# A change to a kernel

A Trainium2 kernel in raw Bass. Each change is traced through the code before it is run; then its result is given, and at the end why.

## The inputs

From the reference program:

~~~python
D_MODEL = 1024
BATCH = 1
SEQ = 512
DEPTH = 1
DEC_BATCH = 8
DEC_SEQ = 4
PAST_LEN = 256
PAGE_SIZE = 128
PLE_DIM = 256
D_FF = 2816
GLA_HEADS = 4
GLA_DK = 64
GLA_DV = 128
GLA_RANK = 16
GLA_GATE_TEMP = 16.0
GLA_CHUNK = 64
SB_HEADS = 8
SB_DH = 64
SB_QBLOCK = 128
SB_BIAS_INIT = -8.0
EPS = 1e-6
GLA_QK_W = GLA_HEADS * GLA_DK
GLA_V_W = GLA_HEADS * GLA_DV
SB_W = SB_HEADS * SB_DH
MIX_WIDTH = GLA_V_W + SB_W
IN_SIZES = (GLA_QK_W, GLA_QK_W, GLA_V_W, GLA_V_W, GLA_RANK, SB_W, SB_W, SB_W)
IN_WIDTH = 2 * GLA_QK_W + 2 * GLA_V_W + GLA_RANK + 3 * SB_W
kernel_name = 'hymba_gla_stickbreak_macaron_decoder_step'
_drawn_inputs = setup_inputs
def setup_inputs(seed: int = 0) -> dict:
    key = jax.random.key(seed)
    ks = jax.random.split(key, 40)
    n_pages = PAST_LEN // PAGE_SIZE
    used = DEC_BATCH * n_pages
    n_pool = used + used // 4
    def nrm(k, shape, scale=1.0):
        return jax.random.normal(k, shape, jnp.float32) * scale
    def gain(k, n):
        return 1.0 + nrm(k, (DEPTH, n), 0.05)
    page_table = jax.random.permutation(ks[0], n_pool)[:used].reshape(DEC_BATCH, n_pages).astype(jnp.int32)
    return {
        'x_prompt': nrm(ks[1], (BATCH, SEQ, D_MODEL)),
        'x_sample': nrm(ks[2], (DEC_BATCH, DEC_SEQ, D_MODEL)),
        'cache_sb_k': nrm(ks[3], (DEPTH, n_pool, PAGE_SIZE, SB_HEADS, SB_DH)),
        'cache_sb_v': nrm(ks[4], (DEPTH, n_pool, PAGE_SIZE, SB_HEADS, SB_DH)),
        'state_gla': nrm(ks[5], (DEPTH, DEC_BATCH, GLA_HEADS, GLA_DK, GLA_DV)),
        'page_table': page_table,
        'p_prompt': nrm(ks[6], (DEPTH, BATCH, SEQ, PLE_DIM)),
        'p_sample': nrm(ks[7], (DEPTH, DEC_BATCH, DEC_SEQ, PLE_DIM)),
        'f1_pre': gain(ks[8], D_MODEL),
        'f1_in': nrm(ks[9], (DEPTH, D_MODEL, 2 * D_FF), D_MODEL ** -0.5),
        'f1_out': nrm(ks[10], (DEPTH, D_FF, D_MODEL), D_FF ** -0.5),
        'f1_post': gain(ks[11], D_MODEL),
        'mix_pre': gain(ks[12], D_MODEL),
        'w_in': nrm(ks[13], (DEPTH, D_MODEL, IN_WIDTH), D_MODEL ** -0.5),
        'gate_w': nrm(ks[14], (DEPTH, GLA_RANK, GLA_QK_W), GLA_RANK ** -0.5),
        'gate_b': nrm(ks[15], (DEPTH, GLA_QK_W), 0.1),
        'gla_norm': gain(ks[16], GLA_DV),
        'sb_norm': gain(ks[17], SB_DH),
        'sb_bias': SB_BIAS_INIT + nrm(ks[28], (DEPTH, SB_HEADS), 0.1),
        'w_out': nrm(ks[18], (DEPTH, MIX_WIDTH, D_MODEL), MIX_WIDTH ** -0.5),
        'mix_post': gain(ks[19], D_MODEL),
        'f2_pre': gain(ks[20], D_MODEL),
        'f2_in': nrm(ks[21], (DEPTH, D_MODEL, 2 * D_FF), D_MODEL ** -0.5),
        'f2_out': nrm(ks[22], (DEPTH, D_FF, D_MODEL), D_FF ** -0.5),
        'f2_post': gain(ks[23], D_MODEL),
        'ple_pre': gain(ks[24], D_MODEL),
        'ple_w_gate': nrm(ks[25], (DEPTH, D_MODEL, D_MODEL), D_MODEL ** -0.5),
        'ple_w_up': nrm(ks[26], (DEPTH, PLE_DIM, D_MODEL), PLE_DIM ** -0.5),
        'ple_post': gain(ks[27], D_MODEL),
    }
def setup_inputs(seed=0):
    import zlib
    import numpy as np
    out = dict(_drawn_inputs(seed))
    spreads = {}
    factors = {'gla_norm': 3.476,
     'sb_bias': 8.0,
     'f2_pre': 2.957,
     'f2_post': 4.226,
     'ple_pre': 19.1,
     'ple_post': 3.482}
    for name, (base, spread) in spreads.items():
        noise = np.random.default_rng([zlib.crc32(name.encode()), seed]).standard_normal(out[name].shape)
        drawn = base * np.exp(spread * noise) if base else spread * noise
        out[name] = __import__('jax').numpy.asarray(drawn.astype(out[name].dtype))
    for name, factor in factors.items():
        out[name] = (out[name] * factor).astype(out[name].dtype)
    return out
~~~

## The kernel

This version passes the check below. Parts that the changes do not touch are left out, as marked.

~~~python
from contextlib import ExitStack
import concourse.bass as bass
from concourse import mybir
F32 = mybir.dt.float32
F32R = mybir.dt.float32r
I32 = mybir.dt.int32
U32 = mybir.dt.uint32
ALU = mybir.AluOpType
ACT = mybir.ActivationFunctionType
P = 128
D_MODEL = 1024
SEQ = 512
DEC_BATCH = 8
DEC_SEQ = 4
N_SAMPLE = DEC_BATCH * DEC_SEQ
T = SEQ + N_SAMPLE
HALF = T // 2
KD = D_MODEL // P
# ... lines 19 to 21 left out
GLA_HEADS, GLA_DK, GLA_DV, GLA_RANK = 4, 64, 128, 16
# ... lines 23 to 26 left out
GROUPS = (12, 10)
G_MAX = max(GROUPS)
SLOT = 8 * 256
# ... lines 30 to 32 left out
VEC = {"f1_pre": 0, "f1_post": 8, "mix_pre": 16, "mix_post": 24, "f2_pre": 32, "f2_post": 40,
       "ple_pre": 48, "ple_post": 56, "gate_b": 64, "gla_norm": 66, "sb_norm": 67}
N_VEC = 68
GQ, GK, GG, SQ, SK, SV, GV = 0, 2, 4, 8, 12, 16, 20
# ... lines 37 to 40 left out
class Step:
    def __init__(self, c, i=0):
        self.c, self.i = c, i
        self.n = c + 2 * i
    def parity(self, base):
        return (base + self.c) % 2
    def half(self, base):
        return (base + self.c) // 2 + self.i
def steps(eng, first, end, body):
    pairs = (end - first) // 2
    if pairs > 1:
        with eng.Fori(0, pairs) as i:
            body(Step(first, i))
            body(Step(first + 1, i))
    elif pairs:
        body(Step(first))
        body(Step(first + 1))
    if (end - first) % 2:
        body(Step(end - 1))
def plan():
    at, w, t = {}, 0, 0
# ... lines 62 to 71 left out
        at[name] = (w, t)
# ... lines 73 to 77 left out
def build(nc, a, o):
    at = plan()
# ... lines 80 to 89 left out
    with ctx:
# ... lines 91 to 98 left out
        with nc.sbuf_tensor("w_hi", [P, 2, SLOT], F32R) as w_hi, nc.sbuf_tensor("w_lo", [P, 2, SLOT], F32R) as w_lo:
# ... lines 100 to 120 left out
        sum_sq = sb("sum_sq", [P, T])
# ... lines 122 to 125 left out
        with nc.sbuf_tensor("p_hi", [P, 2, T], F32R) as p_hi, nc.sbuf_tensor("p_lo", [P, 2, T], F32R) as p_lo:
            pass
        with nc.sbuf_tensor("w_extra", [P, 3 * 1280], F32R) as w_extra:
            pass
        extra = sb("extra", [P, 3 * 1280])
        with nc.sbuf_tensor("a_hi", [P, KD, T], F32R) as a_hi, nc.sbuf_tensor("a_lo", [P, KD, T], F32R) as a_lo:
# ... lines 132 to 139 left out
        with nc.sbuf_tensor("h_hi", [P, G_MAX, T], F32R) as h_hi, nc.sbuf_tensor("h_lo", [P, G_MAX, T], F32R) as h_lo:
            pass
        with nc.sbuf_tensor("proj", [P, 24, 2, HALF], F32) as proj:
            pass
        with nc.sbuf_tensor("p_raw", [P, 2, T], F32) as p_raw, nc.sbuf_tensor("e", [P, KD, 2, HALF], F32) as e:
# ... lines 145 to 221 left out
        sig = {n: sem(n) for n in names}
# ... lines 223 to 226 left out
        W0 = {n: v[0] for n, v in at.items()}
        T0 = {n: v[1] for n, v in at.items()}
        SQ_BASE = {0: 0, 1: 8, 3: 15, 5: 21, 7: 28}
        SUMMED = {0: 8, 1: 7, 3: 6, 5: 7, 7: 6}
        A_BASE = [0, 8, 24, 32, 48]
        sum_quad = {0: (T0["f1_up0"] + 1) % 2, 1: (T0["f1_down1"] + KD - 1) % 2, 2: T0["in"] % 2,
                    3: T0["f2_up0"] % 2, 4: T0["f2_up0"] % 2, 5: (T0["f2_down1"] + KD - 1) % 2, 6: T0["gate"] % 2,
                    7: T0["end"] % 2}
        EDGES = {0: "in", 1: "f2_up0", 2: "gate"}
        LAST = {0: ("f1_down1", KD - 1), 1: ("out", 3), 2: ("f2_down1", KD - 1), 3: ("gate", 3)}
        def slot_pair(w):
            return w_hi[:, w % 2, :], w_lo[:, w % 2, :]
        h_flat = [t_[:].rearrange("p k t -> p (k t)") for t_ in (h_hi, h_lo)]
        PLACED = {W0["in"] + 2: (w_extra[:, 2560:2688], w_extra[:, 2688:2816]),
# ... lines 241 to 253 stand in the diff
        def banks(quad, first, n):
            return PS[:, 4 * quad + first:4 * quad + first + n, 0:HALF]
        def full(eng, t, quad_free=None):
            eng.wait_ge(sig["psum_full"], t + 1)
        def ticket(st, name):
            base = T0[name]
            return base + st.n, st.parity(base), st.half(base)
        def embed_ticket(s_):
            return T0["embed"] + s_ - 1 if s_ else T0["embed_first"]
# ... lines 263 to 267 left out
        def _(sp):
# ... lines 269 to 273 left out
            def up(name, g0):
                def parts(st, slot):
                    src = a[f"{name}_in"][bass.ds(g0 + st.n, 1)].rearrange("a p n -> p (a n)")
                    return [(raw[:, slot, c * 1024:(c + 1) * 1024], src[:, c * 1024:(c + 1) * 1024]) for c in range(2)]
                return parts
# ... lines 279 to 289 left out
            def stage(name, n, parts, first=0):
                w0 = W0[name]
                steps(sp, first, n, lambda st: load(w0 + st.n, st.parity(w0), parts(st, st.parity(w0))))
# ... lines 293 to 364 left out
        def _(pe):
# ... lines 366 to 372 left out
            def dense(quad, pair, tiles, n_k, rhs, ready=None, width=P, only=None):
                stride = tiles * width
                for k in range(n_k):
                    if ready:
                        ready(k)
                    for c in range(tiles) if only is None else (only,):
                        cols = slice(k * stride + c * width, k * stride + (c + 1) * width)
                        for n, (wt, act) in enumerate(((pair[0], rhs[0]), (pair[0], rhs[1]), (pair[1], rhs[0]))):
                            for half in range(2):
                                last = mm(PS[0:width, 4 * quad + 2 * c + half, 0:HALF], wt[:, cols],
                                          act[:, k, half * HALF:(half + 1) * HALF],
                                          start=(k == 0 and n == 0), stop=(k == n_k - 1 and n == 2))
                return last
            def dense_half(quad, pair, tiles, k, n_k, rhs, half, width=P):
                stride, tok = tiles * width, slice(half * HALF, (half + 1) * HALF)
# ... lines 388 to 400 left out
            def post_sum(j, half):
                quad, tok, summed = sum_quad[j], slice(half * HALF, (half + 1) * HALF), SUMMED[j]
                pe.wait_ge(sig["sq_used"], SQ_BASE[j] + summed)
                for k in range(summed - 1, KD):
                    if k == summed:
                        pe.wait_ge(sig["edge_sq"], 2 * (j // 2) + half + 1)
                    squares = sum_sq if k < summed else sq[:, k % 2, :]
                    last = mm(PS[:, 4 * quad + 2 + half, 0:HALF], ones[:], squares[:, tok],
                              start=(k < summed), stop=(k == KD - 1))
                last.then_inc(sig["sum_full"], 1)
            def pre_sum(j, half):
                quad, at_ = sum_quad[j], half * HALF
                pe.wait_ge(sig["pre_ready"], j - 2 + half + 1)
                mm(PS[:, 4 * quad + half, HALF:512], ones[:], sum_sq[:, at_:at_ + TAIL], start=True, stop=True)
                mm(PS[:, 4 * quad + 2 + half, HALF:2 * HALF - TAIL], ones[:], sum_sq[:, at_ + TAIL:at_ + HALF],
                   start=True, stop=True).then_inc(sig["sum_full"], 1)
            def edge_last(b, rhs, n_k, tiles, ready=None):
# ... lines 418 to 422 left out
                for half in range(2):
                    for k in range(n_k):
# ... lines 425 to 427 left out
                        if half and k == (4 if tiles == 1 else 2):
                            if tiles == 2:
                                open_t(t + 1)
                            post_sum(2 * b + 1, 0)
                    last.then_inc(sig["psum_full" if half else "half_full"], 1)
            def edge_first(b, stage_no, sums=True):
                name = EDGES[b]
                both = [(ticket(Step(c), name), placed(name, Step(c))) for c in range(2)]
                weights(W0[name] + 1)
                for (t, quad, use), pair in both:
                    open_ticket(t, quad, use)
                for half in range(2):
                    for k in range(KD):
                        pe.wait_ge(sig["a_lo_ready"], A_BASE[stage_no] + 8 * half + k + 1)
                        for (t, quad, use), pair in both:
# ... lines 443 to 454 stand in the diff
                tiles = 2 if width == P else 1
                weights(W0[name] + 2)
                for half in range(2):
                    if half:
                        open_ticket(t, quad, use)
                    else:
# ... lines 461 to 476 stand in the diff
                open_ticket(t, quad, use)
                dense(quad, placed("f1_up0", st), 2, KD, A, ready).then_inc(sig["psum_full"], 1)
                st = Step(1)
                t, quad, use = ticket(st, "f1_up0")
                weights(W0["f1_up0"] + 1)
                open_ticket(t, quad, use)
                dense(quad, placed("f1_up0", st), 2, KD, A, only=0)
                first_sum()
                pe.wait_ge(sig["sum_free"], 1)
                dense(quad, placed("f1_up0", st), 2, KD, A, only=1).then_inc(sig["psum_full"], 1)
            A = (a_hi, a_lo)
            H = (h_hi, h_lo)
            def a_tiles(stage_no):
                def ready(k):
                    if stage_no == 0 and k in (0, 2):
                        pe.wait_ge(sig["first_lo"], k // 2 + 1)
                    elif stage_no == 0 and k == KD // 2:
                        weights(0)
                    pe.wait_ge(sig["a_lo_ready"], A_BASE[stage_no] + k + 1)
                return ready
            def h_tiles(first):
                return lambda k: pe.wait_ge(sig["h_lo_ready"], first + k + 1)
            def embed(s_):
# ... lines 500 to 503 left out
                pe.wait_ge(sig["p_lo_ready"], 1)
                open_t(t)
                for k in range(2):
                    for c in range(2):
                        for n, (wt, act) in enumerate(((w_hi, p_hi), (w_hi, p_lo), (w_lo, p_hi))):
# ... lines 509 to 513 left out
                    if k == 0 and s_ == 0:
                        post_sum(5, 1)
                last.then_inc(sig["psum_full"], 1)
# ... lines 517 to 523 stand in the diff
            product("f1_up0", GROUPS[0], 2, KD, A, first=2)
            ffn("f1", 0, 0)
            edge_first(0, 1)
            edge_second(0, width=GLA_RANK)
            def rest_tile(n):
                st = Step(n)
                t, quad, use = ticket(st, "rest")
                weights(W0["rest"] + n)
                open_ticket(t, quad, use)
                dense(quad, placed("rest", st), 1, KD, A).then_inc(sig["psum_full"], 1)
# ... lines 534 to 563 left out
            def level(g):
# ... lines 565 to 583 left out
                for c in range(N_CH):
                    tok = slice(c * P, (c + 1) * P)
# ... lines 586 to 789 left out
            for i in range(KD):
                t = T0["merge"] + i
                open_t(t)
                pe.wait_ge(sig["m_sq"], i + 1)
                for half in range(2):
# ... lines 795 to 801 stand in the diff
            product("f2_up0", GROUPS[0], 2, KD, A, first=3)
            ffn("f2", 2, F_TILES)
            for s_ in range(4):
                embed(s_)
            edge_first(2, 4, sums=False)
            edge_second(2)
            edge_last(3, A, KD, 2)
            post_sum(7, 1)
        up_base = {"f1_up0": 0, "f1_up1": GROUPS[0], "f2_up0": F_TILES, "f2_up1": F_TILES + GROUPS[0]}
        h_slot = lambda name: 0
        @block.scalar
        def _(act):
            fn = nc.scalar.activation
            def split_into(pair, nxt, name, width):
                w0 = W0[name]
                slot = nxt.parity(w0)
                act.wait_ge(raw_in[slot], 32 * (nxt.half(w0) + slot))
                fn(pair[0][:, 0:width], raw[:, slot, 0:width], ACT.Copy).then_inc(sig["split_hi"], 1)
            def split(st, name, t):
                nxt = Step(st.c + 1, st.i)
                if t is not None:
                    act.wait_ge(sig["psum_full"], t)
                split_into(slot_pair(W0[name] + nxt.c), nxt, name, widths[W0[name] + nxt.c])
            def split_edge(name, c, t):
                st = Step(c)
                act.wait_ge(sig["psum_full"], t)
                split_into(placed(name, st), st, name, widths[W0[name] + c])
            def norm(j, half=None):
                quad, n = sum_quad[j], 2 * j + (half or 0) if j else 1
                act.wait_ge(sig["sum_full"], n)
                if half is None:
                    r = rstd[:, 0]
                    ins = fn(r, banks(quad, 2, 2), ACT.Ln, bias=eps[:], scale=1.0 / D_MODEL)
                else:
                    r = rstd[:, j % 2, half, :]
                    if j % 2:
                        ins = fn(r, half_bank(quad, 1, half), ACT.Ln, bias=eps[:], scale=1.0 / D_MODEL)
                    else:
                        fn(r[:, 0:TAIL], PS[:, 4 * quad + half, HALF:512], ACT.Ln, bias=eps[:], scale=1.0 / D_MODEL)
                        ins = fn(r[:, TAIL:HALF], PS[:, 4 * quad + 2 + half, HALF:2 * HALF - TAIL], ACT.Ln, bias=eps[:],
# ... lines 842 to 850 left out
            def edge_squares(b, half):
# ... lines 852 to 854 left out
                tok = slice(half * HALF, (half + 1) * HALF)
# ... lines 856 to 860 left out
                if SUMMED[j] == KD - 1:
                    ins = fn(sq[:, 1, tok], y[:, KD - 1, half, :], ACT.Square)
                else:
                    ins = fn(sq[:, :, tok], y[:, KD - 2:KD, half, :], ACT.Square)
                ins.then_inc(sig["edge_sq"], 1)
            def edge(b, name, between=None):
# ... lines 867 to 870 left out
                for half in range(2):
                    for k in range(KD):
                        act.wait_ge(sig["x_ready"], 16 * b + 8 * half + k + 1)
                        xt = x[:, k, half, :]
# ... lines 875 to 886 stand in the diff
                    split(st, name, t)
                    body(st, t, quad, use)
                if not first:
                    one(Step(0))
                    first = 1
                if end is None:
                    steps(act, first, n - 1, one)
                    one(Step(n - 1))
                else:
                    steps(act, first, end, one)
            def up(name):
                base = up_base[name]
                h0 = base % F_TILES
                def body(st, t, quad, use):
                    n = base + st.n
                    act.wait_ge(sig["g_ready"], n + 1)
                    fn(gs, gs, ACT.Silu).then_inc(sig["silu_ready"], 1)
                    act.wait_ge(sig["h_raw"], n + 1)
                    fn(h_hi[:, bass.ds(st.n, 1), :].rearrange("p a t -> p (a t)"), flat(us),
                       ACT.Copy).then_inc(sig["h_hi_ready"], 1)
                return body
            def down0(st, t, quad, use):
                full(act, t)
                act.wait_ge(sig["sq_used"], 8)
                fn(y[:, bass.ds(st.n, 1)].rearrange("p k a t -> p (k a) t"), banks(quad, 0, 2),
                   ACT.Copy).then_inc(psum_free[quad], 1)
            def down1(j):
                def body(st, t, quad, use):
                    act.wait_ge(psum_free[quad], use + 1)
                    n = SQ_BASE[j] + st.n
                    act.wait_ge(sig["sq_used"], n - 1)
                    fn(sq[:, st.parity(0), :], y[:, bass.ds(st.n, 1)].rearrange("p k a t -> p (k a t)"),
                       ACT.Square).then_inc(sig["sq_ready"], 1)
                return body
            def ffn(name, b, after):
                j = 2 * b + 1
                stage(f"{name}_down0", KD, down0)
# ... lines 924 to 938 stand in the diff
                act.dma_start(raw[:, 0, c0:c1], a["f1_in"][0][:, c0:c1]).then_inc(landed, 16)
            act.wait_ge(sig["vec_in"], 16)
            for k in range(KD):
                act.wait_ge(sig[f"x_in{k}"], 16)
                c = VEC["f1_pre"] + k
                fn(a_hi[:, k, :], flat(x[:, k]), ACT.Copy, scale=vec[:, c:c + 1]).then_inc(sig["a_hi_ready"], 1)
                if k < 3:
                    c0, c1, landed = FIRST[k]
                    act.wait_ge(landed, 16)
                    fn(w_hi[:, 0, c0:c1], raw[:, 0, c0:c1], ACT.Copy).then_inc(sig["first_hi" if k < 2 else "split_hi"], 1)
                fn(flat(y[:, k]), flat(x[:, k]), ACT.Square).then_inc(sig["sq_ready"], 1)
            split(Step(0), "f1_up0", None)
            norm(0)
# ... lines 952 to 961 stand in the diff
                fn(q_dec[p], cum[:, p, :], ACT.Exp, scale=1.0 / 16).then_inc(sig["eb_ready"], 1)
# ... lines 963 to 972 left out
            def outputs(p):
                act.wait_ge(sig["sn_decayed"], p + 1)
                for hh in range(2):
                    h = 2 * p + hh
                    act.wait_ge(sig["og_full"], h + 1)
                    fn(flat(y[:, h])[:, 0:SEQ], PS[:, 2 + hh, :], ACT.Copy).then_inc(sig["og_out"], 1)
# ... lines 979 to 1023 left out
            def logits(p, u):
# ... lines 1025 to 1030 left out
                for hh in range(2):
                    h = 2 * p + hh
                    ins = fn(sb_z[h % 6][:, first:first + width], PS[:, banks_[hh], 0:width], ACT.Identity,
                             bias=bias[:, h:h + 1], scale=SB_DH ** -0.5)
                for at_, b in unit_pages(p, u):
                    ins = page_logits(b, PS[:, banks_[at_], 384:448])
# ... lines 1037 to 1079 left out
            for i in range(KD):
                if i + 1 < KD:
                    head_square(i + 1)
                t, r = T0["merge"] + i, rstd[:, i % 2]
# ... lines 1084 to 1087 left out
                   scale=1.0 / (GLA_DV if i < 4 else SB_DH)).then_inc(psum_free[t % 2], 1)
                act.wait_ge(psum_free[t % 2], t // 2 + 1)
# ... lines 1090 to 1095 stand in the diff
                   ACT.Copy).then_inc(psum_free[quad], 1)
                act.wait_ge(psum_free[quad], use + 1)
                for c in range(2):
# ... lines 1099 to 1131 stand in the diff
                t, quad, use = ticket(Step(n), "gate")
                if n == 1:
                    split_edge("gate", 3, T0["gate"] + 2)
# ... lines 1135 to 1152 left out
        def _(dve):
# ... lines 1154 to 1160 left out
            def split(st, name):
                nxt = Step(st.c + 1, st.i)
                split_into(slot_pair(W0[name] + nxt.c), nxt, name, widths[W0[name] + nxt.c])
            def split_edge(name, c):
                st = Step(c)
                split_into(placed(name, st), st, name, widths[W0[name] + c])
            def input_tile(k, name):
                c = VEC[name] + k
                dve.wait_ge(sig["a_hi_ready"], k + 1)
                v.scalar_tensor_tensor(a_lo[:, k, :], flat(x[:, k]), vec[:, c:c + 1], a_hi[:, k, :].bitcast(F32),
                                       ALU.mult, ALU.subtract).then_inc(sig["a_lo_ready"], 1)
            def edge_update(b, half, k, post):
                c, tok = VEC[post] + k, slice(half * HALF, (half + 1) * HALF)
                v.scalar_tensor_tensor(work[:, k % 2, tok], y[:, k, half, :], vec[:, c:c + 1], rstd[:, 1, half, :],
                                       ALU.mult, ALU.mult).then_inc(sig["upd_ready"], 1)
            def edge_x(b, half, k):
                n, tok = 16 * b + 8 * half + k, slice(half * HALF, (half + 1) * HALF)
                dve.wait_ge(sig["upd_ready"], n + 1)
                v.tensor_tensor(x[:, k, half, :], work[:, k % 2, tok], x[:, k, half, :], ALU.add).then_inc(sig["x_ready"], 1)
            def edge_low(b, half, k, pre, stage_no):
                c, tok = VEC[pre] + k, slice(half * HALF, (half + 1) * HALF)
                dve.wait_ge(sig["a_hi_ready"], A_BASE[stage_no] + 8 * half + k + 1)
# ... lines 1183 to 1222 stand in the diff
                    split(st, name)
                    body(st, t, quad, use)
                if not first:
                    one(Step(0))
                    first = 1
                if end is None:
                    steps(dve, first, n - 1, one)
                    one(Step(n - 1))
                else:
                    steps(dve, first, end, one)
            def up(name, j):
                base = up_base[name]
                def body(st, t, quad, use):
                    n, r = base + st.n, rstd[:, j % 2]
                    full(dve, t)
                    dve.wait_ge(sig["h_lo_ready"], n)
                    v.tensor_tensor(gs, banks(quad, 0, 2), r, ALU.mult).then_inc(sig["g_ready"], 1)
                    v.tensor_tensor(us, banks(quad, 2, 2), r, ALU.mult).then_inc(psum_free[quad], 1)
                    dve.wait_ge(psum_free[quad], use + 1)
                    dve.wait_ge(sig["silu_ready"], n + 1)
                    v.tensor_tensor(us, us, gs, ALU.mult).then_inc(sig["h_raw"], 1)
                    dve.wait_ge(sig["h_hi_ready"], n + 1)
                    hs = bass.ds(st.n, 1)
                    v.tensor_tensor(h_lo[:, hs, :].rearrange("p a t -> p (a t)"), flat(us),
                                    h_hi[:, hs, :].bitcast(F32).rearrange("p a t -> p (a t)"),
                                    ALU.subtract).then_inc(sig["h_lo_ready"], 1)
                return body
            def down1(st, t, quad, use):
                full(dve, t)
                yt = y[:, bass.ds(st.n, 1)].rearrange("p k a t -> p (k a) t")
                v.tensor_tensor(yt, banks(quad, 0, 2), yt, ALU.add).then_inc(psum_free[quad], 1)
# ... lines 1254 to 1259 left out
            def down_half(b):
                name, c = LAST[b]
                t, quad, use = ticket(Step(c), name)
                def out(half):
                    yt = y[:, c, half, :]
                    if half:
                        full(dve, t)
                    else:
                        dve.wait_ge(sig["half_full"], b + 1)
                    v.tensor_tensor(yt, half_bank(quad, 0, half), yt, ALU.add).then_inc(
                        psum_free[quad] if half else sig["y_half"], 1)
                return out
            def mix_half(half):
                name, c = LAST[1]
                t, quad, use = ticket(Step(c), name)
# ... lines 1275 to 1278 left out
                for n in range(2):
                    ins = v.tensor_copy(y[:, 2 * c + n, half, :], half_bank(quad, n, half))
                ins.then_inc(psum_free[quad] if half else sig["y_half"], 1)
            def ffn(name, b, after):
                j = 2 * b
# ... lines 1284 to 1294 stand in the diff
                v.tensor_scalar(vec[:, c:c + 8], vec[:, c:c + 8], 0.5, None, ALU.mult).then_inc(sig["vec_ready"], 1)
            dve.wait_ge(sig["vec_ready"], 2)
            for k in range(KD):
                input_tile(k, "f1_pre")
                if k < 3:
                    c0, c1, _ = FIRST[k]
                    dve.wait_ge(sig["first_hi" if k < 2 else "split_hi"], k + 1 if k < 2 else 1)
                    v.tensor_tensor(w_lo[:, 0, c0:c1], raw[:, 0, c0:c1], w_hi[:, 0, c0:c1].bitcast(F32),
                                    ALU.subtract).then_inc(sig["first_lo" if k < 2 else "split_lo"], 1)
            split(Step(0), "f1_up0")
# ... lines 1305 to 1311 stand in the diff
                dve.wait_ge(sig["rstd_ready"], 2 * 2 + half)
                if half:
                    full(dve, t)
                for c in range(2):
                    ins = v.scalar_tensor_tensor(proj[:, GQ + c, half, :], half_bank(quad, c, half), GLA_DK ** -0.5,
# ... lines 1317 to 1324 stand in the diff
                            rstd[:, 0:1].broadcast_to([P, 2, 2, HALF]), ALU.mult).then_inc(psum_free[quad], 1)
            t, quad, use = ticket(Step(2), "in")
# ... lines 1327 to 1331 left out
            def log_decays():
                for p in range(2):
                    dve.wait_ge(sig["la_full"], p + 1)
                    v.tensor_scalar(la_raw[p].rearrange("p (a t) -> p a t", a=2), PS[:, 2 + 4 * p:4 + 4 * p, 0:HALF],
                                    vec[:, 64 + p:65 + p], None, ALU.add).then_inc(sig["la_sum"], 1)
                    dve.wait_ge(sig["la_sum"], p + 1)
                    v.scalar_tensor_tensor(la_soft[p], la_raw[p], -1.0, la_raw[p], ALU.mult, ALU.max).then_inc(sig["la_abs"], 1)
                for p in range(2):
                    dve.wait_ge(sig["la_log"], 2 * p + 2)
                    v.scalar_tensor_tensor(la_raw[p], la_raw[p], 0.0, la_soft[p], ALU.min,
                                           ALU.subtract).then_inc(sig["la_soft_ready"], 1)
                    dve.wait_ge(sig["la_soft_ready"], p + 1)
                    for c in range(N_CH):
                        tok = slice(c * P, (c + 1) * P)
# ... lines 1346 to 1359 left out
            def pair_products(p):
# ... lines 1361 to 1367 left out
                for hh in range(2):
                    r = slice(64 * hh, 64 * hh + 64)
                    ins = v.tensor_copy(q_new[p][r, :, hh, :], q_dec[p][r, SEQ:T].rearrange("p (b t) -> p b t", t=DEC_SEQ))
# ... lines 1371 to 1382 left out
            def level_q(m):
# ... lines 1384 to 1391 left out
                ins = v.tensor_tensor(upper(q_lev[m % 2]), upper(gq[p]), upper(decay[m % 2]), ALU.mult)
# ... lines 1393 to 1558 left out
            v.tensor_tensor(w_new, z_new, PS[new, 1, 0:256], ALU.subtract).then_inc(sig["d_ready"], 1)
# ... lines 1560 to 1568 left out
            for i in range(KD):
                m_, c = decay[i % 2], (VEC["gla_norm"] if i < 4 else VEC["sb_norm"])
                dve.wait_ge(sig["m_norm"], i + 1)
                if i >= 2:
                    dve.wait_ge(sig["a_lo_ready"], A_BASE[2] + i - 1)
# ... lines 1574 to 1577 left out
                    dve.wait_ge(sig["gg_ready"], 1)
                    out = v.tensor_tensor(m_, m_, flat(proj[:, GG + i]), ALU.mult)
# ... lines 1580 to 1591 stand in the diff
            for half in range(2):
                dve.wait_ge(sig["rstd_ready"], 2 * 4 + half)
                if half:
                    full(dve, t)
                else:
                    dve.wait_ge(sig["h_lo_ready"], n)
                    dve.wait_ge(sig["x_ready"], 16 + 16)
                for c, dst in enumerate((gs, us)):
                    ins = v.tensor_tensor(dst[:, half, :], half_bank(quad, c, half), rstd[:, 0, half, :], ALU.mult)
                    if half:
# ... lines 1602 to 1614 stand in the diff
                    split_edge("gate", 3)
                if n == 0:
                    dve.wait_ge(sig["rstd_ready"], 2 * 6)
                    dve.wait_ge(sig["x_ready"], 16 * 3)
                    work_half = work[:].rearrange("p c (a t) -> p c a t", a=2)
# ... lines 1620 to 1626 stand in the diff
                for c in range(2):
                    if n == 0:
                        ins = v.tensor_tensor(work_half[:, c, 1, :], half_bank(quad, c, 1), rstd[:, 0, 1, :], ALU.mult)
                    else:
                        ins = v.tensor_tensor(work[:, c, :].rearrange("p (a t) -> p a t", a=2), banks(quad, 2 * c, 2),
                                              rstd[:, 0], ALU.mult)
                    ins.then_inc(psum_free[quad] if c else sig["pg_ready"], 1)
                for c in range(2):
                    k = 2 * n + c
# ... lines 1636 to 1642 stand in the diff
                    dve.wait_ge(sig["half_full"], 4)
                    dve.wait_ge(sig["pg_out"], 6)
# ... lines 1645 to 1658 stand in the diff
                    if k < KD:
                        c = VEC["ple_post"] + k
                        if n >= 16 * 3 + 2:
                            dve.wait_ge(sig["x_ready"], n - 1)
                        v.scalar_tensor_tensor(final[k % 2], y[:, k, half, :], vec[:, c:c + 1], rstd[:, 1, half, :],
                                               ALU.mult, ALU.mult).then_inc(sig["upd_ready"], 1)
                    if k:
# ... lines 1666 to 1671 stand in the diff
            made = [0]
            def then(ins):
                ins.then_inc(sig["pool_step"], 1)
# ... lines 1675 to 1681 left out
            pool.sem_inc(sig["masks_made"], 1)
# ... lines 1683 to 1836 left out
    arrays, ins = {}, {}
# ... lines 1838 to 1840 left out
        ins[name] = nc.dram_tensor(f"in_{name}", v.shape, mybir.dt.from_np(v.dtype), kind="ExternalInput").ap()
# ... lines 1842 to 1850 left out
~~~

## The check

Each version is built for the chip and then run in the instruction-level simulator with its race detector on. The run must end, and the outputs must be finite and agree with the reference within bounds. A version can fail by a data race, a semaphore race, a deadlock, NaN or inf, wrong values, a read of memory that it has not written, or a refusal by the build. The simulator fills memory that was never written with NaN and refuses most reads of bytes that still belong to an earlier tile. The race detector takes semaphore waits and drains, with what follows from them, as order. Queue order serves between TensorE's matmuls and transposes, except in the row-tile case below; on another engine it does not order a compute instruction's write after an earlier compute instruction's read, whatever the distance. It also counts as data races, when nothing orders them, two engines on one PSUM bank and 32-partition quadrant, reads included; two matmuls from different row tiles of one tiling mode into one bank and quadrant; and two Pool instructions in which different Q7 cores both read or both write the same 16 partitions, the cores being counted from each operand's start partition. A wait on an engine's compute instruction covers its earlier compute instructions. Most reads of SBUF or PSUM bytes last written under another tensor's name are refused, padding included.

## Change 1, to the kernel above

~~~diff
--- before.py
+++ after.py
@@ -241,13 +241,17 @@
                   W0["rest"]: (w_extra[:, 0:KD * P], w_extra[:, KD * P:2 * KD * P]),
                   W0["gate"] + 1: (h_flat[1][:, 0:SLOT], h_flat[1][:, SLOT:2 * SLOT]),
                   W0["gate"] + 2: slot_pair(W0["embed"]), W0["gate"] + 3: slot_pair(W0["gate"])}
+        a_flat = [t_[:].rearrange("p k t -> p (k t)") for t_ in (a_hi, a_lo)]
         for name in ("f1_down1", "f2_down1"):
-            PLACED[W0[name] + KD - 1] = tuple(t_[:].rearrange("p k t -> p (k t)")[:, 0:1280] for t_ in (a_hi, a_lo))
-        for w in (W0["out"] + 3, W0["f2_up0"] + 2):
-            PLACED[w] = (h_flat[0][:, 8 * T:8 * T + SLOT], h_flat[1][:, 8 * T:8 * T + SLOT])
+            for n in range(3):
+                PLACED[W0[name] + 5 + n] = tuple(t_[:, 1280 * n:1280 * (n + 1)] for t_ in a_flat)
+        for w, tile in ((W0["out"] + 2, 8), (W0["out"] + 3, 4), (W0["f2_up0"] + 2, 8)):
+            PLACED[w] = tuple(t_[:, tile * T:tile * T + SLOT] for t_ in h_flat)
         def placed(name, st):
             w = W0[name] + st.c
             return PLACED[w] if st.i == 0 and w in PLACED else slot_pair(w)
+        def edge_splits(last, after):
+            return {4: [(last, 5), (last, 6)], 5: [(last, 7), after[0]], 6: [after[1]], 7: after[2:]}
         def half_bank(quad, c, half):
             return PS[:, 4 * quad + 2 * c + half, 0:HALF]
         TAIL = 512 - HALF
@@ -443,12 +447,10 @@
                             last = dense_half(quad, pair, 2, k, KD, (a_hi, a_lo), half)
                             if half and k == KD - 1:
                                 last.then_inc(sig["psum_full"], 1)
-                        if k == 0:
-                            if half:
-                                pre_sum(2 * b + 2, 0)
-                            elif sums:
-                                post_sum(2 * b + 1, 1)
-                pre_sum(2 * b + 2, 1)
+                        if half and k == 2:
+                            pre_sum(2 * b + 2, 0)
+                        elif sums and not half and k == 0:
+                            post_sum(2 * b + 1, 1)
             def edge_second(b, width=P):
                 name, st = EDGES[b], Step(2)
                 t, quad, use = ticket(st, name)
@@ -461,16 +463,24 @@
                         pe.wait_ge(sig["half_free"], b + 1)
                     for k in range(KD):
                         last = dense_half(quad, placed(name, st), tiles, k, KD, (a_hi, a_lo), half, width)
+                        if half == 0 and k == (1 if tiles == 2 else 3):
+                            pre_sum(2 * b + 2, 1)
                 last.then_inc(sig["psum_full"], 1)
-            def product(name, n, tiles, n_k, rhs, ready=None, first=0, end=None):
+            def product(name, n, tiles, n_k, rhs, ready=None, first=0, loop=None, end=None):
                 def body(st, ready=None):
                     t, quad, use = ticket(st, name)
                     weights(W0[name] + st.n)
                     open_ticket(t, quad, use)
-                    dense(quad, slot_pair(W0[name] + st.c), tiles, n_k, rhs, ready).then_inc(sig["psum_full"], 1)
+                    dense(quad, placed(name, st), tiles, n_k, rhs, ready).then_inc(sig["psum_full"], 1)
                 if not first:
                     body(Step(0), ready)
-                steps(pe, first or 1, end or n, body)
+                    first = 1
+                if end is None:
+                    steps(pe, first, n, body)
+                    return
+                steps(pe, first, loop, body)
+                for c in range(loop, end):
+                    body(Step(c))
             def first_up(ready):
                 st = Step(0)
                 t, quad, use = ticket(st, "f1_up0")
@@ -517,7 +527,7 @@
             def ffn(name, b, first):
                 product(f"{name}_down0", KD, 1, GROUPS[0], H, h_tiles(first))
                 product(f"{name}_up1", GROUPS[1], 2, KD, A)
-                product(f"{name}_down1", KD, 1, GROUPS[1], H, h_tiles(first + GROUPS[0]), end=KD - 1)
+                product(f"{name}_down1", KD, 1, GROUPS[1], H, h_tiles(first + GROUPS[0]), loop=5, end=KD - 1)
                 edge_last(b, H, GROUPS[1], 1)
             pe.wait_ge(sig["masks_made"], 1)
             first_up(a_tiles(0))
@@ -795,7 +805,7 @@
                     last = mm(PS[:, 4 * (t % 2) + half, 0:HALF], (ones if i < 4 else ones64)[:],
                               sq[:, i % 2, half * HALF:(half + 1) * HALF], start=True, stop=True)
                 last.then_inc(sig["psum_full"], 1)
-            product("out", 4, 2, KD, A, a_tiles(2), end=3)
+            product("out", 4, 2, KD, A, a_tiles(2), loop=1, end=3)
             edge_last(1, A, KD, 2)
             edge_first(1, 3)
             edge_second(1)
@@ -875,12 +885,12 @@
                         fn(a_hi[:, k, half * HALF:(half + 1) * HALF], xt, ACT.Copy,
                            scale=vec[:, c0 + k:c0 + k + 1]).then_inc(sig["a_hi_ready"], 1)
                         fn(y[:, k, half, :], xt, ACT.Square).then_inc(sig["pre_sq"], 1)
-                        if half == 0 and k == (0 if between else 1):
+                        if half == 0 and k == (0 if between else 4):
                             norm(j, 1)
                         elif half == 1 and k == 4:
                             norm(j + 1, 0)
-                        if between and half == 0:
-                            between(k)
+                        if between:
+                            between(half, k)
             def stage(name, n, body, first=0, end=None):
                 def one(st):
                     t, quad, use = ticket(st, name)
@@ -924,15 +934,13 @@
                 stage(f"{name}_up1", GROUPS[1], up(f"{name}_up1"))
                 nc.scalar.preload_act_table_set("natural_log_exp_and_others")
                 last = f"{name}_down1"
-                stage(last, KD, down1(j), end=KD - 2)
-                for c in (KD - 2, KD - 1):
+                stage(last, KD, down1(j), end=4)
+                for c in range(4, KD):
                     t, quad, use = ticket(Step(c), last)
+                    for nxt, c_ in edge_splits(last, after)[c]:
+                        split_edge(nxt, c_, t)
                     if c < KD - 1:
-                        split_edge(last, KD - 1, t)
                         down1(j)(Step(c), t, quad, use)
-                    else:
-                        for nxt, c_ in after:
-                            split_edge(nxt, c_, t)
             nc.scalar.preload_act_table_set("natural_log_exp_and_others")
             act.dma_start(vec[:], a["vec"]).then_inc(sig["vec_in"], 16)
             for c0, c1, landed in FIRST:
@@ -952,10 +960,8 @@
             nc.scalar.preload_act_table(ACT.Silu)
             up("f1_up0")(Step(0), *ticket(Step(0), "f1_up0"))
             stage("f1_up0", GROUPS[0], up("f1_up0"), first=1)
-            ffn("f1", 0, (("in", 0), ("in", 1)))
+            ffn("f1", 0, [("in", 0), ("in", 1), ("in", 2), ("rest", 0)])
             edge(0, "mix_pre")
-            split_edge("in", 2, T0["in"])
-            split_edge("rest", 0, T0["in"])
             norm(2, 1)
             def pair_decays(p):
                 act.wait_ge(sig["cum_ready"], 2)
@@ -1090,6 +1096,8 @@
                 fn(r, r, ACT.Exp, scale=-0.5).then_inc(sig["m_norm"], 1)
                 act.wait_ge(sig["m_ready"], i + 1)
                 fn(a_hi[:, i, :], decay[i % 2], ACT.Copy).then_inc(sig["a_hi_ready"], 1)
+                if i in (2, 6):
+                    split_edge("out", 1 if i == 2 else 2, T0["merge"])
             def out_body(st, t, quad, use):
                 full(act, t)
                 fn(y[:, 2 * st.c:2 * st.c + 2].rearrange("p k a t -> p (k a) t"), banks(quad, 0, 4),
@@ -1099,33 +1107,35 @@
                     square(3, 2 * st.c + c, flat(y[:, 2 * st.c + c]))
             for n in range(3):
                 t, quad, use = ticket(Step(n), "out")
-                split_edge("out", n + 1, t)
-                out_body(Step(n), t, quad, use)
-                if n == 1:
+                if n == 0:
+                    split_edge("out", 3, t)
                     act.wait_ge(sig["p_in"], 16)
                     fn(p_hi[:], p_raw[:], ACT.Copy).then_inc(sig["p_hi_ready"], 1)
-            for c in range(2):
-                split_edge("f2_up0", c, T0["out"] + 3)
+                else:
+                    split_edge("f2_up0", n - 1, t)
+                out_body(Step(n), t, quad, use)
+            split_edge("f2_up0", 2, T0["out"] + 3)
             edge(1, "f2_pre")
-            split_edge("f2_up0", 2, T0["out"] + 4)
             norm(4, 1)
+            split_edge("f2_up0", 3, T0["f2_up0"] + 2)
             nc.scalar.preload_act_table(ACT.Silu)
-            up("f2_up0")(Step(0), *ticket(Step(0), "f2_up0"))
-            up("f2_up0")(Step(1), *ticket(Step(1), "f2_up0"))
-            stage("f2_up0", GROUPS[0], up("f2_up0"), first=2)
-            ffn("f2", 2, (("embed", 0), ("gate", 0)))
+            for c in range(3):
+                up("f2_up0")(Step(c), *ticket(Step(c), "f2_up0"))
+            stage("f2_up0", GROUPS[0], up("f2_up0"), first=3)
+            ffn("f2", 2, [("embed", 0), ("gate", 0)])
             def e_tiles(n):
                 t = embed_ticket(n)
                 full(act, t)
                 fn(e[:, 2 * n:2 * n + 2].rearrange("p k a t -> p (k a) t"), banks(t % 2, 0, 4),
                    ACT.Copy).then_inc(psum_free[t % 2], 1)
-            def between(k):
-                if k % 2 == 0:
+            def between(half, k):
+                if half == 0 and k % 2:
                     e_tiles(k // 2)
-                if k == 1:
+                if half == 0 and k == 4:
                     split_edge("gate", 1, T0["f2_down1"] + KD)
+                if half and k == 2:
+                    split_edge("gate", 2, T0["embed"] + 3)
             edge(2, "ple_pre", between)
-            split_edge("gate", 2, T0["embed"] + 3)
             norm(6, 1)
             nc.scalar.preload_act_table(ACT.Sigmoid)
             for n in range(3):
@@ -1183,40 +1193,37 @@
                 v.scalar_tensor_tensor(a_lo[:, k, tok], x[:, k, half, :], vec[:, c:c + 1], a_hi[:, k, tok].bitcast(F32),
                                        ALU.mult, ALU.subtract).then_inc(sig["a_lo_ready"], 1)
             def edge_add(b, half, k):
-                if k == 0:
-                    return
                 tok = slice(half * HALF, (half + 1) * HALF)
-                n = 14 * b + 7 * half + k - 1
+                n = 12 * b + 6 * half + k - 1
                 dve.wait_ge(sig["pre_sq"], 16 * b + 8 * half + k + 1)
                 if k > 1:
                     dve.wait_ge(sig["pre_add"], n)
-                v.tensor_tensor(sum_sq[:, tok], y[:, 0, half, :] if k == 1 else sum_sq[:, tok], y[:, k, half, :],
-                                ALU.add).then_inc(sig["pre_add"], 1)
-                if k == KD - 1:
-                    dve.wait_ge(sig["pre_add"], n + 1)
-                    dve.sem_inc(sig["pre_ready"], 1)
+                ins = v.tensor_tensor(sum_sq[:, tok], y[:, 0, half, :] if k == 1 else sum_sq[:, tok], y[:, k, half, :],
+                                      ALU.add)
+                ins.then_inc(sig["pre_ready" if k == KD - 1 else "pre_add"], 1)
             def edge(b, post, pre, stage_no, last_out, between=None):
                 last_out(0)
                 for half in range(2):
                     dve.wait_ge(sig["rstd_ready"], 2 * (2 * b + 1) + half)
-                    edge_update(b, half, 0, post)
                     for k in range(KD):
-                        if k + 1 < KD:
-                            if k:
-                                dve.wait_ge(sig["x_ready"], 16 * b + 8 * half + k)
-                            edge_update(b, half, k + 1, post)
+                        if k > 1:
+                            dve.wait_ge(sig["x_ready"], 16 * b + 8 * half + k - 1)
+                        edge_update(b, half, k, post)
+                        if k > 2:
+                            edge_add(b, half, k - 2)
+                        elif half and k:
+                            edge_add(b, 0, KD - 3 + k)
                         edge_x(b, half, k)
                         if half == 0 and k == 0:
                             last_out(1)
                         if k:
                             edge_low(b, half, k - 1, pre, stage_no)
-                        if k > 1:
-                            edge_add(b, half, k - 2)
-                        if between and half == 0 and k == 3:
-                            between()
+                        if between:
+                            between(half, k)
                     edge_low(b, half, KD - 1, pre, stage_no)
-                    edge_add(b, half, KD - 2)
-                    edge_add(b, half, KD - 1)
+            def edge_rest(b):
+                for k in (KD - 2, KD - 1):
+                    edge_add(b, 1, k)
             def stage(name, n, body, first=0, end=None):
                 def one(st):
                     t, quad, use = ticket(st, name)
@@ -1284,11 +1291,12 @@
                 stage(f"{name}_down0", KD, lambda st, t, quad, use: None)
                 stage(f"{name}_up1", GROUPS[1], up(f"{name}_up1", j))
                 last = f"{name}_down1"
-                stage(last, KD, down1, end=KD - 2)
-                split_edge(last, KD - 1)
-                down1(Step(KD - 2), *ticket(Step(KD - 2), last))
-                for nxt, c in after:
-                    split_edge(nxt, c)
+                stage(last, KD, down1, end=4)
+                for c in range(4, KD):
+                    for nxt, c_ in edge_splits(last, after)[c]:
+                        split_edge(nxt, c_)
+                    if c < KD - 1:
+                        down1(Step(c), *ticket(Step(c), last))
             dve.wait_ge(sig["vec_in"], 16)
             for name in ("f1_post", "f2_post"):
                 c = VEC[name]
@@ -1305,7 +1313,7 @@
             dve.wait_ge(sig["rstd_ready"], 1)
             up("f1_up0", 0)(Step(0), *ticket(Step(0), "f1_up0"))
             stage("f1_up0", GROUPS[0], up("f1_up0", 0), first=1)
-            ffn("f1", 0, (("in", 0), ("in", 1)))
+            ffn("f1", 0, [("in", 0), ("in", 1), ("in", 2), ("rest", 0)])
             edge(0, "f1_post", "mix_pre", 1, down_half(0))
             t, quad, use = ticket(Step(0), "in")
             for half in range(2):
@@ -1317,8 +1325,7 @@
                                                  rstd[:, 0, half, :], ALU.mult, ALU.mult)
                 ins.then_inc(psum_free[quad] if half else sig["half_free"], 1)
                 if half == 0:
-                    split_edge("in", 2)
-                    split_edge("rest", 0)
+                    edge_rest(0)
             t, quad, use = ticket(Step(1), "in")
             full(dve, t)
             v.tensor_tensor(proj[:, GK:GK + 2], banks(quad, 0, 4).rearrange("p (c a) t -> p c a t", c=2),
@@ -1580,12 +1587,12 @@
                 out.then_inc(sig["m_ready"], 1)
                 dve.wait_ge(sig["a_hi_ready"], A_BASE[2] + i + 1)
                 v.tensor_tensor(a_lo[:, i, :], m_, a_hi[:, i, :].bitcast(F32), ALU.subtract).then_inc(sig["a_lo_ready"], 1)
-            for n in range(3):
-                split_edge("out", n + 1)
-                if n == 1:
-                    dve.wait_ge(sig["p_hi_ready"], 1)
-                    v.tensor_tensor(p_lo[:], p_raw[:], p_hi[:].bitcast(F32), ALU.subtract).then_inc(sig["p_lo_ready"], 1)
-            for c in range(2):
+                if i in (2, 6):
+                    split_edge("out", 1 if i == 2 else 2)
+            split_edge("out", 3)
+            dve.wait_ge(sig["p_hi_ready"], 1)
+            v.tensor_tensor(p_lo[:], p_raw[:], p_hi[:].bitcast(F32), ALU.subtract).then_inc(sig["p_lo_ready"], 1)
+            for c in range(3):
                 split_edge("f2_up0", c)
             edge(1, "mix_post", "f2_pre", 3, mix_half)
             n, t, quad, use = F_TILES, *ticket(Step(0), "f2_up0")
@@ -1602,13 +1609,20 @@
                         ins.then_inc(psum_free[quad] if c else sig["g_ready"], 1)
                 if half == 0:
                     ins.then_inc(sig["half_free"], 1)
-                    split_edge("f2_up0", 2)
+                    edge_rest(1)
+            split_edge("f2_up0", 3)
             dve.wait_ge(psum_free[quad], use + 1)
             up_tail(n, 0)
-            up("f2_up0", 4)(Step(1), *ticket(Step(1), "f2_up0"))
-            stage("f2_up0", GROUPS[0], up("f2_up0", 4), first=2)
-            ffn("f2", 2, (("embed", 0), ("gate", 0)))
-            edge(2, "f2_post", "ple_pre", 4, down_half(2), lambda: split_edge("gate", 1))
+            for c in (1, 2):
+                up("f2_up0", 4)(Step(c), *ticket(Step(c), "f2_up0"))
+            stage("f2_up0", GROUPS[0], up("f2_up0", 4), first=3)
+            ffn("f2", 2, [("embed", 0), ("gate", 0)])
+            def between(half, k):
+                if half == 0 and k == 4:
+                    split_edge("gate", 1)
+                if half and k == 4:
+                    split_edge("gate", 2)
+            edge(2, "f2_post", "ple_pre", 4, down_half(2), between)
             for n in range(3):
                 t, quad, use = ticket(Step(n), "gate")
                 if n == 1:
@@ -1620,7 +1634,7 @@
                     for c in range(2):
                         ins = v.tensor_tensor(work_half[:, c, 0, :], half_bank(quad, c, 0), rstd[:, 0, 0, :], ALU.mult)
                     ins.then_inc(sig["half_free"], 1)
-                    split_edge("gate", 2)
+                    edge_rest(2)
                     dve.wait_ge(sig["rstd_ready"], 2 * 6 + 1)
                 full(dve, t)
                 dve.wait_ge(sig["pg_out"], 2 * n)
@@ -1636,7 +1650,7 @@
                     dve.wait_ge(sig["pg_sig"], k + 1)
                     v.tensor_tensor(flat(y[:, k]), work[:, c, :], flat(e[:, k]), ALU.mult).then_inc(sig["pg_out"], 1)
             t, quad, use = ticket(Step(3), "gate")
-            def gate_half(half):
+            def gate_logits_half(half):
                 if half:
                     full(dve, t)
                 else:
@@ -1645,14 +1659,14 @@
                 for c in range(2):
                     ins = v.tensor_tensor(work_half[:, c, half, :], half_bank(quad, c, half), rstd[:, 0, half, :], ALU.mult)
                 ins.then_inc(sig["pg_half"], 1)
+            def gate_out_half(half):
                 dve.wait_ge(sig["pg_sig"], 6 + half + 1)
                 v.tensor_tensor(y[:, 6:8, half, :], work_half[:, :, half, :], e[:, 6:8, half, :], ALU.mult).then_inc(
                     psum_free[quad] if half else sig["y_half"], 1)
-            gate_half(0)
+            gate_logits_half(0)
+            gate_out_half(0)
             final = [scratch(extra_flat, HALF * n, [P, HALF]) for n in range(2)]
             for half in range(2):
-                if half:
-                    gate_half(1)
                 dve.wait_ge(sig["rstd_ready"], 2 * 7 + half)
                 for k in range(KD + 1):
                     n = 16 * 3 + 8 * half + k
@@ -1666,6 +1680,10 @@
                         dve.wait_ge(sig["upd_ready"], n)
                         xt = x[:, k - 1, half, :]
                         v.tensor_tensor(xt, final[(k - 1) % 2], xt, ALU.add).then_inc(sig["x_ready"], 1)
+                    if half == 0 and k == 2:
+                        gate_logits_half(1)
+                    elif half == 0 and k == 4:
+                        gate_out_half(1)
         @block.gpsimd
         def _(pool):
             g = nc.gpsimd
~~~

### Trace

1. Hunks, in order.
 - `PLACED`: `down1` 5..7 go to `a_hi/a_lo` columns 0, 1280 and 2560; `out`+2 to `h_*` tile 8, `out`+3 to tile 4, `f2_up0`+2 to tile 8; `edge_splits` is new.
 - `edge_first`/`edge_second`: `pre_sum(.,0)` moves to half 1, k=2; `pre_sum(.,1)` moves into `edge_second` half 0.
 - `product`: uses `placed`, with new `loop`. `ffn` gets loop=5, `out` gets loop=1, end=3.
 - ACT `edge`: `norm(j,1)` at k=4, `between(half, k)`. ACT `ffn`: splits from c=4 on.
 - ACT: `in` 2 and `rest` 0 split in the ffn; `out` 1 and 2 split inside the merge; `f2_up0` 0..3 and `gate` 2 splits move.
 - DVE `edge`: updates, adds and `pre_add` counts change; `edge_rest` is new. The splits follow ACT.
 - DVE tail: `gate_half` is cut in two and half 1 moves into the final loop.

2. Column ranges. An `a_*` row is 8*544 = 4352 elements, and 3*1280 = 3840 fits. An `h_*` row is 6528; tile 8 covers 4352..6400, tile 4 covers 2176..4224. They are disjoint.

3. Do the `down1` splits overwrite weights in use? ACT waits `psum_full >= t`, so all tickets below t are done.
 - c=4: 5 and 6 go into `a`, last read by `up1`, finished.
 - c=5: 7 goes into `a`; `after[0]`, weight number `down1`+8, takes the slot of `down1` 4, whose ticket is done.
 - c=6: `after[1]` takes the slot of 3, done.
 - c=7: `in` 2 and `rest` 0 go into separate `w_extra` ranges, 2560..2816 and 0..2048. For f2 the slice `after[2:]` is empty.
 The raw order 4, 5, 6, 7, then `in` 0, 1, 2 and `rest` 0 stays monotone on ACT and DVE alike.

4. PE side: `steps(pe, 1, 5)` runs pairs (1,2) and (3,4), then Step 5 and 6 read `placed`, and `edge_last` takes 7. Inside `Fori`, `st.i` is symbolic and `placed` evaluates `st.i == 0 and w in PLACED`. The c values there are 1, 2 or 3, 4, none in `PLACED`, so either truth value gives `slot_pair`. Whether such a comparison may be made at build time is not shown.

5. Can ACT's edge writes to `a_hi` meet `down1` 7 in half 1? `post_sum(j,0)` is issued inside that half, so `rstd` alone does not close it. The opening of ACT `edge` (867-870) is left out. Step 7 occupied `a_*` before as well, at tile 0, which the k=0 edge write hits earliest; the new range starts in tile 4 and is reached later. DVE's `a_lo` write follows `a_hi_ready`. The move adds no earlier contact.

6. `edge_add` counts: `n = 12b + 6*half + k - 1`. For b=0 half 0, k=1 makes `pre_add` 1; k=2 waits 1; k=6 waits 5 and makes 6; k=7 waits 6 and increments `pre_ready`. Half 0 issues k=1..5 at loop k=3..7; half 1 issues k=6 and 7 at loop k=1 and 2 (`KD - 3 + k`). Half 1 k=1 makes 7, k=2 waits 7, k=7 waits 12. b=1 starts at 12. `pre_sum` waits `j - 2 + half + 1`: 1, 2, then 3, 4. They match.

7. Work buffers: `edge_update` k waits `x_ready >= 16b+8half+k-1`, the completion of `edge_x(k-2)`, which read the same `work[:, k%2, tok]`. For k=0,1 of half 1 the columns are another half's. `edge_x` waits `upd_ready` n+1. Closed.

8. Does `sum_sq` half 1 get overwritten while `post_sum(.,1)` reads it? The first write is in half 1 k=3, behind DVE's wait for `rstd_ready` 2(2b+1)+1, which comes from `norm(j,1)` after `sum_full`. It is ordered.

9. Cycle in the first edge? `norm(j,1)` at ACT half 0 k=4 needs `post_sum(1,1)`, issued after `a_lo_ready` of k=0, which DVE gives at its k=1. DVE waits directly for that norm only in half 1. `norm(j+1,0)` at half 1 k=4 needs `pre_sum(.,0)`, which needs `a_lo` k=2 and `pre_ready` 1, given at DVE half 1 k=2. No circle.

10. PSUM: `pre_sum(.,0)` starts banks +0 and +2 of the ticket-0 quad during half 1, whose open groups are in banks +1 and +3. `pre_sum(.,1)` starts +1 and +3 during `edge_second` half 0, whose groups are in +0 and +2 of that quad. The Trainium skill's PSUM page says the start clears only bits of the whole bank, not data; ticket 0 half 1 is complete, so its columns 0..272 survive. DVE reads them only after `rstd_ready` of half 1, hence after the matmul and ACT's read. In the first edge, bank +3 of the post sum is rewritten by step 1 half 1, behind `a_lo` of half 1, hence behind `norm(j,1)`.

11. `edge_second` half 0 at k=1 or 3 waits for `pre_ready` of half 1. DVE increments `half_free`, then runs `edge_rest(b)`, then waits for the second rstd. ACT has finished all `pre_sq`. This closes for b=0, 1 and 2.

12. `out` weights: +1 takes the second slot at merge i=2; +2 goes to `h` tile 8 at i=6; +3 to tile 4 at n=0. `h_hi`,`h_lo` (2*6528) cover `proj` (24*544 = 13056). Tile 4 meets GG 4..7 and SV; GG is read in merge i<4, and ACT has waited `m_ready` 8 before writing. Tile 8 meets SQ and GV; attention matmuls are behind ACT's wait for the merge's `m_ready`. `p_raw` is tiles 0..1, untouched. Where `decay` lies, and what comes around the `p_raw` load, are left out.

13. `f2_up0`: 0 at n=1 waits `out`+1, its slot's reader `out` 0 done. 1 at n=2 waits `out` 1. 2 takes tile 8 after `out` 2. 3 waits tickets 0 and 1. Step 3's stage splits 4 after ticket 2. ACT and DVE both run Step 0, 1, 2 unsplit, then first=3: `steps(3, 11)` is four pairs, then Step 11. PE: four pairs 3..10, then 11.

14. `gate` 1 at half 0 k=4 waits all of `down1`, then writes `h_lo` columns 0..4096. `gate` 2 at ACT half 1 k=2 waits for the last embed ticket; that ticket needs `e_tiles` of half 0 and nothing of ACT's loop in half 1. DVE takes it at half 1 k=4, after supplying `x_ready` for k=2. `e` covers `h_hi` tiles 2..9, apart from `h_lo`.

15. Tail: `gate_logits_half(1)` at k=2 and `gate_out_half(1)` at k=4 still follow `rstd_ready` 14, and nothing ACT needs before `pg_sig` 8 is later than before. They write `y[:,6:8,1]` and work half 1, while the loop reads `y` half 0 and `final`. Half 1 still waits `rstd_ready` 15.

16. No printed line gives a fault. The riskiest new access is the early `out`+2 split over `proj`, closed by `m_ready`; the residual risk is in unseen SP waits and scratch placement. The forecast is a pass.

Verdict before the run: it passes the check (chance of passing: 72 in 100).

### Result

The version was refused by the build.

~~~text
ValueError: Cannot take boolean of RuntimeValue at compile time! Try & or | instead
  line 479, in product: steps(pe, first, n, body)
  line 53, in steps: body(Step(first, i))
  line 474, in body: dense(quad, placed(name, st), tiles, n_k, rhs, ready).then_inc(sig["psum_full"], 1)
  line 252, in placed: return PLACED[w] if st.i == 0 and w in PLACED else slot_pair(w)
~~~

## Trying a fix

The message says that a RuntimeValue was asked for its boolean while the kernel was being built. `steps` runs `body(Step(first, i))` inside `Fori`, so `st.i` is the loop's run-time value. The change made `product` call `placed(name, st)`, where `st.i == 0 and w in PLACED` tests that value first. Step 4 of the trace left exactly this open. The first such loop is `f1_up0` with first=2, c 2 and 3. A repair must settle looped steps without testing `st.i`. No looped c of `product` is a placed one: 1 and 2, 2 and 3 for `f1_up0`, or 3 and 4 for `f2_up0`. Asking `w in PLACED` first therefore suffices. Mending `placed` covers all callers and keeps the placed steps 5 and 6; no other printed line tests `st.i`.

~~~diff
--- before.py
+++ after.py
@@ -250,5 +250,5 @@
         def placed(name, st):
             w = W0[name] + st.c
-            return PLACED[w] if st.i == 0 and w in PLACED else slot_pair(w)
+            return PLACED[w] if w in PLACED and st.i == 0 else slot_pair(w)
         def edge_splits(last, after):
             return {4: [(last, 5), (last, 6)], 5: [(last, 7), after[0]], 6: [after[1]], 7: after[2:]}
~~~

For every looped step `w in PLACED` is a plain False, so `slot_pair(w)` is taken and the run-time value is never tested; the fixed steps have `st.i` equal to the number 0. The patch adds no instruction or wait. The remaining risk is a fault that the refusal hid: the early `out` splits and the earlier `p_hi` write may meet scratch whose placement is left out. The printed counts and waits close, which favours a pass. Chance of passing: 70 in 100.

The patched version failed with a data race.

~~~text
RaceCondition: Single-core race (core 0)
WRITE(p_hi) without proper synchronization with prior op READ(extra) which is DVE instruction #461, but this WRITE is only synchronized with DVE instructions through #460.
Prior Instruction I-9180 : DVE TensorTensor wait:S[a_hi_ready]>=32 out=[dt.float32r@a_lo_set+3808:[[4352, 128], [1, 544]]] in=[dt.float32@extra_set+544:[[3840, 128], [1, 544]], dt.float32@a_hi_set+3808:[[4352, 128], [1, 544]]] op=AluOpType.subtract  update:S[a_lo_ready]++1
Current Instruction I-7780 : ACT Activation wait:S[p_in]>=16 out=[dt.float32r@p_hi_set:[[1088, 128], [1, 1088]]] in=[dt.float32@p_raw_set:[[1088, 128], [1, 1088]], 0, 1, 0] func=ActivationFunctionType.Copy  update:S[p_hi_ready]++1
~~~

### A second try, on top of the first

The first fault is gone: the build ended and the simulator ran, so a second fault, hidden by the refusal, now shows. ACT #I-7780 writes `p_hi` while DVE #461, I-9180, may still read the 544 elements of `extra` from 544; `p_hi` spans 0..1087 of the same bytes. That read is `m_`, `decay[1]`, in the merge's `a_lo` subtract of tile 7: offset 3808 is 7*544 and its wait is 32. The change moved the write from n == 1 to n == 0. At n == 1, `full` of `out` 0 lay before it, and that ticket needs all eight `a_lo` tiles. At n == 0 the split waits only for the merge tickets. ACT must therefore wait for `a_lo_ready` 24+8 = 32 first. This keeps the early place, and DVE's `p_lo` write follows through `p_hi_ready`.

~~~diff
--- before.py
+++ after.py
@@ -1110,4 +1110,5 @@
                 if n == 0:
                     split_edge("out", 3, t)
+                    act.wait_ge(sig["a_lo_ready"], A_BASE[2] + KD)
                     act.wait_ge(sig["p_in"], 16)
                     fn(p_hi[:], p_raw[:], ACT.Copy).then_inc(sig["p_hi_ready"], 1)
~~~

The awaited increment is the racing subtract's own, number 32, and it covers all earlier DVE instructions. No circle arises: that subtract needs only ACT's `a_hi` of tile 7, issued before, and DVE waits for `p_hi_ready` only afterwards. Later increments of `a_lo_ready` belong to edges 1 and 2 and come after `p_hi_ready`. What may remain is a further fault in the moved splits or the edges after the merge, which the run had not reached. Chance of passing: 72 in 100.

The patched version passed the check.

The run confirms that both edits together pass the check. The first edit alone built and then met the race; the second was not run alone. Nothing was run on a chip. The patch cures both faults and keeps the change. It gives up only the `p_hi` copy's overlap with the merge's last subtract, which would be unsafe. Returning the copy to n == 1 would put it behind `full` of `out` 0 again, which orders it after the same subtract; that version was not run. "The split waits only for the merge tickets" is false: `split_into` also waits for `raw_in`. "The printed counts and waits close" was false for `p_hi`.

## Why change 1 failed

The rule that decides the refusal comes from the message: a runtime value has no boolean while the kernel is built, and Python's `and` asks for one. Before the change, the body in `product` called `slot_pair(W0[name] + st.c)`, so the condition never met a loop variable.

The second rule is the check's: a write on one engine must be ordered after another engine's earlier reads of the same bytes, by waits or drains and what follows from them, whatever name the bytes carry.

On a chip. The build refuses this version, so no program exists and nothing reaches a chip.

The trace in hindsight. Step 4 met the exact expression and went wrong. It noted that `st.i` is symbolic, then argued that "either truth value gives `slot_pair`", and left whether the comparison may be made as "not shown". The result of a branch was checked, not whether Python can take it. The printed code pointed there: the removed line called `slot_pair` directly in a body that also runs under `Fori`, while `placed` served only fixed steps. Step 16 then said that no printed line gives a fault, dropping the open point of step 4.

Step 4 also gave the loop's c values wrongly as 1, 2 or 3, 4. In `steps(pe, 1, 5)` both pairs come from `Step(1, i)` and `Step(2, i)`, so c is 1 or 2 throughout. The loop of `f1_up0` with `first=2` has 2 and 3, and that of `f2_up0` with `first=3` has 3 and 4. None of these weights is in `PLACED`; the refusal would come either way, since `st.i == 0` is tested first.

The trace also passed over the move of the copy into `p_hi`. Step 12 cleared `p_raw`, the copy's source, but did not ask what still read the bytes of its destination. It did name the placement of `decay` as left out, and step 16 named scratch placement as the residual risk. The first run that was built showed that risk to be real, and the patched version closes it.

To carry over. When a change calls a helper from a body that also runs under a device loop, check each Python `if`, `and`, `or`, `not` or conditional expression in the helper for the loop variable: here a comparison with it has no boolean at build time, whichever branch would be right.
